# A change to a kernel

A Trainium2 kernel in raw Bass. Each change is traced through the code before it is run; then its result is given, and at the end why.

## The inputs

From the reference program:

~~~python
D_MODEL = 1024
BATCH = 1
SEQ = 2048
DEPTH = 1
MIX_WIDTH = D_MODEL
WIDTH_A = MIX_WIDTH // 2
WIDTH_B = MIX_WIDTH - WIDTH_A
HEADS_A = 4
HEAD_DIM_A = WIDTH_A // HEADS_A
GROUPS_B = 4
CHUNK = 128
CONV_K = 3
PLE_DIM = 256
EPS = 1e-6
SPLITS = [WIDTH_A, WIDTH_A, WIDTH_A, WIDTH_B, WIDTH_B, WIDTH_B, WIDTH_B]
PROJ_WIDTH = sum(SPLITS)
kernel_name = "hybrid_sgu_shortconv_ple_trunk"
_drawn_inputs = setup_inputs
def setup_inputs(seed: int = 0) -> dict:
    key = jax.random.key(seed)
    ks = jax.random.split(key, 16)
    f32 = jnp.float32
    x = jax.random.normal(ks[0], (BATCH, SEQ, D_MODEL), f32)
    p = jax.random.normal(ks[1], (DEPTH, BATCH, SEQ, PLE_DIM), f32)
    norm_g = 1.0 + 0.02 * jax.random.normal(ks[2], (DEPTH, D_MODEL), f32)
    w_in = jax.random.normal(ks[3], (DEPTH, D_MODEL, PROJ_WIDTH), f32) * D_MODEL ** -0.5
    ln_v_g = 1.0 + 0.02 * jax.random.normal(ks[4], (DEPTH, WIDTH_A), f32)
    ln_v_b = 0.02 * jax.random.normal(ks[5], (DEPTH, WIDTH_A), f32)
    w_s = 0.5 * jax.random.normal(ks[6], (DEPTH, HEADS_A, CHUNK, CHUNK), f32) * CHUNK ** -0.5
    b_s = 1.0 + 0.1 * jax.random.normal(ks[7], (DEPTH, HEADS_A, CHUNK), f32)
    conv_w = jax.random.normal(ks[8], (DEPTH, WIDTH_B, CONV_K), f32) * CONV_K ** -0.5
    w_out = jax.random.normal(ks[9], (DEPTH, MIX_WIDTH, D_MODEL), f32) * MIX_WIDTH ** -0.5
    ple_norm_g = 1.0 + 0.02 * jax.random.normal(ks[10], (DEPTH, D_MODEL), f32)
    w_ple_gate = jax.random.normal(ks[11], (DEPTH, D_MODEL, D_MODEL), f32) * D_MODEL ** -0.5
    w_ple_proj = 0.5 * jax.random.normal(ks[12], (DEPTH, PLE_DIM, D_MODEL), f32) * PLE_DIM ** -0.5
    final_g = 1.0 + 0.02 * jax.random.normal(ks[13], (D_MODEL,), f32)
    return {"x": x, "p": p, "norm_g": norm_g, "w_in": w_in, "ln_v_g": ln_v_g,
            "ln_v_b": ln_v_b, "w_s": w_s, "b_s": b_s, "conv_w": conv_w,
            "w_out": w_out, "ple_norm_g": ple_norm_g, "w_ple_gate": w_ple_gate,
            "w_ple_proj": w_ple_proj, "final_g": final_g}
def setup_inputs(seed=0):
    import zlib
    import numpy as np
    out = dict(_drawn_inputs(seed))
    spreads = {}
    factors = {'norm_g': 3.172,
     'ln_v_g': 64.0,
     'ln_v_b': 64.0,
     'ple_norm_g': 64.0,
     'final_g': 7.519,
     'p': 7.726,
     'b_s': 5.361,
     'w_ple_gate': 8.0,
     'w_ple_proj': 7.731}
    for name, (base, spread) in spreads.items():
        noise = np.random.default_rng([zlib.crc32(name.encode()), seed]).standard_normal(out[name].shape)
        drawn = base * np.exp(spread * noise) if base else spread * noise
        out[name] = __import__('jax').numpy.asarray(drawn.astype(out[name].dtype))
    for name, factor in factors.items():
        out[name] = (out[name] * factor).astype(out[name].dtype)
    return out
~~~

## The kernel

This version passes the check below.

~~~python
from contextlib import ExitStack
import concourse.bass as bass
from concourse import mybir
P = 128
HALF = 512
F32 = mybir.dt.float32
F32R = mybir.dt.float32r
I32 = mybir.dt.int32
BF16 = mybir.dt.bfloat16
ALU = mybir.AluOpType
ACT = mybir.ActivationFunctionType
EPS = 1e-6
RSQRT_MAGIC = 0x5F3759DF
NEWTON_ROUNDS = 3
V0, T0, O0, G0, UNITS = 0, 4, 28, 36, 46
Q = 4 * UNITS
PARTS = ("z_a", "u", "h", "gate_c", "gate_b", "z_b")
O_CHUNKS = ((4, 5), (6, 7), (0, 1), (2, 3))
def unit_kind(u):
    if u < T0:
        return "V", 0, u
    if u < O0:
        return "T", (u - T0) // 6, (u - T0) % 6
    if u < G0:
        return "O", (u - O0) // 4, (u - O0) % 4
    half, part = divmod(u - G0, 5)
    return ("P", half, 0) if part == 0 else ("G", half, part - 1)
READERS = (["act"] * 4 + ["dve", "dve", "act", "dve", "dve", "dve"] * 4 + ["dve"] * 8 + ["act"] * 16)
ACC_BANKS = 6
ACT_READS = READERS.count("act")
DVE_READS = READERS.count("dve")
def acc_index(u, tile):
    kind, a, part = unit_kind(u)
    if kind == "V":
        return tile
    if kind == "T":
        return u
    if kind == "O":
        return 28 + 4 * a + tile
    return 36 + 8 * a + (4 if kind == "G" else 0) + tile
def reads_through(n):
    return READERS[:n + 1].count(READERS[n])
JOBS_AFTER = {
    27: [("mix", 0, 0), ("mix", 1, 0)],
    28: [("mix", 2, 0), ("mix", 3, 0)],
    29: [("xt", 0, 0), ("xt", 0, 1)],
    30: [("pt", 0, 0), ("pt", 1, 0)],
    31: [("xt", 1, 0), ("xt", 1, 1)],
    32: [("x1t", 0, 0), ("x1t", 1, 0)],
    33: [("x1t", 2, 0), ("x1t", 3, 0)],
    36: [("x1t", 0, 1), ("x1t", 1, 1)],
    37: [("x1t", 2, 1), ("x1t", 3, 1)],
    41: [("xt", 2, 0), ("xt", 2, 1)],
    42: [("xt", 3, 0), ("xt", 3, 1)],
}
JOBS = sum(len(v) for v in JOBS_AFTER.values())
PRO_JOBS = 10
def jobs_of(last):
    return [(u, job) for u in sorted(JOBS_AFTER) for job in JOBS_AFTER[u] if not (last and job[0] == "xt")]
def build(nc, x, p, norm_g, w_in, ln_v_g, ln_v_b, w_s, b_s, conv_w, w_out, ple_norm_g, w_ple_gate,
          w_ple_proj, final_g, out):
    _, seq, d = x.shape
    width = ln_v_g.shape[1]
    heads, chunk = b_s.shape[1], b_s.shape[2]
    ple = p.shape[3]
    KC = d // P
    TILES = HALF // P
    BLOCKS = seq // HALF
    KP = ple // P
    assert (KC, TILES, heads, chunk, width, KP) == (8, 4, 4, P, HALF, 2)
    COLUMN0 = {"u": 0, "v": width, "z_a": 2 * width, "h": 3 * width, "gate_b": 4 * width,
               "gate_c": 5 * width, "z_b": 6 * width}
    x_tiles = x[0].rearrange("(b i p) d -> b i p d", i=TILES, p=P)
    x_block = x[0].rearrange("(b i p) d -> b p i d", i=TILES, p=P)
    p_block = p[0, 0].rearrange("(b i p) c -> b p i c", i=TILES, p=P)
    out_tiles = out[0].rearrange("(b i p) d -> b i p d", i=TILES, p=P)
    w_in_k = w_in[0].rearrange("(k p) n -> p k n", p=P)
    w_out_k = w_out[0].rearrange("(k p) n -> p k n", p=P)
    w_gate_k = w_ple_gate[0].rearrange("(k p) n -> p k n", p=P)
    w_proj_k = w_ple_proj[0].rearrange("(k p) n -> p k n", p=P)
    with ExitStack() as ctx:
        def sb(name, shape, dt):
            return ctx.enter_context(nc.sbuf_tensor(name, shape, dt))
        def sem(name):
            return ctx.enter_context(nc.semaphore(name))
        hn_hi = sb("hn_hi", [P, KC, HALF], F32R)
        hn_lo = sb("hn_lo", [P, KC, HALF], F32R)
        mix_hi = sb("mix_hi", [P, KC, HALF], F32R)
        mix_lo = sb("mix_lo", [P, KC, HALF], F32R)
        x1_hi = sb("x1_hi", [P, KC, HALF], F32R)
        x1_lo = sb("x1_lo", [P, KC, HALF], F32R)
        pt_hi = sb("pt_hi", [P, KP, HALF], F32R)
        pt_lo = sb("pt_lo", [P, KP, HALF], F32R)
        wst_hi = sb("wst_hi", [P, heads, P], F32R)
        wst_lo = sb("wst_lo", [P, heads, P], F32R)
        w_hi = sb("w_hi", [P, 2, 2 * HALF], F32R)
        w_lo = sb("w_lo", [P, 2, 2 * HALF], F32R)
        ones_r = sb("ones_r", [P, P], F32R)
        w_raw = sb("w_raw", [P, 2, 2 * HALF], F32)
        x_in = sb("x_in", [P, 2, d], F32)
        x_res = sb("x_res", [P, TILES, d], F32)
        norm_b = sb("norm_b", [P, d], F32)
        final_b = sb("final_b", [P, d], F32)
        uz = sb("uz", [P, TILES, HALF], F32)
        v_raw = sb("v_raw", [P, TILES, HALF], F32)
        mix_add = sb("mix_add", [P, heads, P], F32)
        p_nat = sb("p_nat", [P, TILES, ple], F32)
        ident = sb("ident", [P, P], F32)
        xc = sb("xc", [P, HALF + 2], F32)
        xc_tail = sb("xc_tail", [P, heads, 2], F32)
        conv = sb("conv", [P, HALF], F32)
        h_copy = sb("h_copy", [P, HALF], F32)
        gate = sb("gate", [P, 2, HALF], F32)
        branch = sb("branch", [P, 2, HALF], F32)
        square = sb("square", [P, d], BF16)
        ln_g_c = sb("ln_g_c", [P, heads], F32)
        ln_b_c = sb("ln_b_c", [P, heads], F32)
        conv_c = sb("conv_c", [P, heads, 3], F32)
        ple_c = sb("ple_c", [P, KC], F32)
        bn = sb("bn", [P, TILES, 6], F32)
        mean_var = sb("mean_var", [P, TILES, 2], F32)
        sums = sb("sums", [P, 16], F32)
        var = sb("var", [P, 16], F32)
        shifted = sb("shifted", [P, 16], I32)
        rstd = sb("rstd", [P, 16], F32)
        newton = sb("newton", [P, 16], F32)
        warm = sb("warm", [P, 2], F32)
        C_V, C_X, C_X1, C_X2 = 0, 4, 8, 12
        acc = ctx.enter_context(nc.psum_tensor("acc", [P, ACC_BANKS, HALF], F32))
        small = ctx.enter_context(nc.psum_tensor("small", [P, 2, HALF], F32))
        w_landed = [sem("w_landed0"), sem("w_landed1")]
        x_first_landed = [sem(f"x_first_landed{i}") for i in range(TILES)]
        x_in_landed = [sem("x_in_landed0"), sem("x_in_landed1")]
        x_res_landed = sem("x_res_landed")
        p_landed = sem("p_landed")
        norm_landed = sem("norm_landed")
        const_landed = sem("const_landed")
        out_stored = sem("out_stored")
        quarters = sem("quarters")
        mix_done = sem("mix_done")
        xt_done = sem("xt_done")
        pt_done = sem("pt_done")
        x1t_done = sem("x1t_done")
        wst_done = sem("wst_done")
        w_hi_ready = sem("w_hi_ready")
        acc_read_act = sem("acc_read_act")
        sigmoid_ready = sem("sigmoid_ready")
        branch_hi_ready = sem("branch_hi_ready")
        v_hi_ready = sem("v_hi_ready")
        small_hi_ready = sem("small_hi_ready")
        squares_done = sem("squares_done")
        w_lo_ready = sem("w_lo_ready")
        acc_read_dve = sem("acc_read_dve")
        small_read = sem("small_read")
        v_norm_ready = sem("v_norm_ready")
        v_lo_ready = sem("v_lo_ready")
        branch_ready = sem("branch_ready")
        branch_lo_ready = sem("branch_lo_ready")
        xn_ready = sem("xn_ready")
        x2_ready = sem("x2_ready")
        y_ready = sem("y_ready")
        rstd_ready = sem("rstd_ready")
        vec_step = sem("vec_step")
        ident_ready = sem("ident_ready")
        masked = sem("masked")
        pool_set = sem("pool_set")
        VEC_PRO, VEC_BLOCK = 23, 92
        EVENTS_PRO, EVENTS = 2, 5
        block = ctx.enter_context(nc.Block())
        def w_source(u):
            kind, a, part = unit_kind(u % UNITS)
            if kind == "V":
                return w_in_k[:, 2 * part:2 * part + 2, COLUMN0["v"]:COLUMN0["v"] + HALF]
            if kind == "T":
                c = COLUMN0[PARTS[part]] + a * P
                return w_in_k[:, :, c:c + P]
            cols = slice(a * HALF, (a + 1) * HALF)
            if kind == "O":
                k = O_CHUNKS[part][0]
                return w_out_k[:, k:k + 2, cols]
            if kind == "P":
                return w_proj_k[:, :, cols]
            return w_gate_k[:, 2 * part:2 * part + 2, cols]
        def w_view(t, u):
            k = KC if unit_kind(u % UNITS)[0] == "T" else 2
            return t[:, u % 2, :].rearrange("p (k n) -> p k n", k=k)
        def quarter(b, u, tile=3):
            return b * Q + 4 * u + tile + 1
        def event(b, e):
            return b * EVENTS + EVENTS_PRO + e + 1
        def over_blocks(eng, body):
            with eng.Fori(0, BLOCKS - 1) as b:
                body(b, False)
            body(BLOCKS - 1, True)
        @block.sync
        def _(sp):
            def load_w(b, u):
                if not (isinstance(b, int) and b == 0 and u < 2):
                    sp.wait_ge(w_lo_ready, b * UNITS + u - 1)
                sp.dma_start(w_view(w_raw, u), w_source(u)).then_inc(w_landed[u % 2], 16)
            sp.sem_inc(out_stored, 16 * TILES)
            for i in range(TILES):
                sp.dma_start(x_res[:, i, :], x_tiles[0, i]).then_inc(x_first_landed[i], 16)
                if i == 1:
                    load_w(0, 0)
                    sp.dma_start(norm_b[:, :], norm_g[0:1, :].to_broadcast([P, d])).then_inc(norm_landed, 16)
            load_w(0, 1)
            sp.dma_start(uz[:, 0, :].rearrange("t (h s) -> t h s", h=heads),
                         w_s[0].rearrange("h t s -> t h s")).then_inc(const_landed, 16)
            sp.dma_start(uz[:, 1, :], b_s.rearrange("l h t -> l (h t)").to_broadcast([P, heads * P])).then_inc(const_landed, 16)
            load_w(0, 2)
            with nc.allow_non_contiguous_dma(reason="a few hundred parameters, once"):
                sp.dma_start(ln_g_c[:, :], ln_v_g[0].rearrange("(h p) -> p h", p=P)).then_inc(const_landed, 16)
                sp.dma_start(ln_b_c[:, :], ln_v_b[0].rearrange("(h p) -> p h", p=P)).then_inc(const_landed, 16)
                sp.dma_start(conv_c[:, :, :], conv_w[0].rearrange("(h p) k -> p h k", p=P)).then_inc(const_landed, 16)
                sp.dma_start(ple_c[:, :], ple_norm_g[0].rearrange("(k p) -> p k", p=P)).then_inc(const_landed, 16)
            load_w(0, 3)
            sp.dma_start(final_b[:, :], final_g.rearrange("(l n) -> l n", l=1).to_broadcast([P, d])).then_inc(const_landed, 16)
            load_w(0, 4)
            def body(b, last):
                for u in range(5, UNITS if last else UNITS + 5):
                    load_w(b, u)
                    if u == 12:
                        sp.wait_ge(out_stored, (b + 1) * (16 * TILES))
                        sp.wait_ge(xt_done, b * 8 + 8)
                        sp.dma_start(x_res[:, :, :], x_block[b]).then_inc(x_res_landed, 16)
                        sp.dma_start(p_nat[:, :, :], p_block[b]).then_inc(p_landed, 16)
                    if u == 5 and not last:
                        for i in (0, 1):
                            sp.wait_ge(xt_done, b * 8 + 6 + 2 * i)
                            sp.dma_start(x_in[:, i, :], x_tiles[b + 1, i]).then_inc(x_in_landed[i], 16)
                    if u in (31, 33) and not last:
                        i = 2 if u == 31 else 3
                        sp.wait_ge(xt_done, b * 8 + 8 + 2 * (i - 1))
                        sp.dma_start(x_in[:, i % 2, :], x_tiles[b + 1, i]).then_inc(x_in_landed[i % 2], 16)
                for i in range(TILES):
                    sp.wait_ge(y_ready, b * TILES + i + 1)
                    sp.dma_start(out_tiles[b, i], x_res[:, i, :]).then_inc(out_stored, 16)
            over_blocks(sp, body)
            sp.wait_ge(out_stored, (BLOCKS + 1) * TILES * 16)
        @block.gpsimd
        def _(pool):
            pool.memset(warm[:, 0:1], 0.0).then_inc(pool_set, 1)
            pool.memset(ident[:, :], 0.0).then_inc(pool_set, 1)
            pool.memset(xc_tail[:, :, :], 0.0).then_inc(pool_set, 1)
            pool.wait_ge(pool_set, 3)
            pool.affine_select(out=ident[:, :], in_=ident[:, :], compare_op=ALU.not_equal, fill=1.0, base=0,
                               pattern=[[-1, P]], channel_multiplier=1).then_inc(ident_ready, 1)
            for u in (0, 1):
                pool.wait_ge(w_hi_ready, u + 1)
                pool.tensor_tensor(w_lo[:, u, :], w_raw[:, u, :], w_hi[:, u, :].bitcast(F32),
                                   ALU.subtract).then_inc(w_lo_ready, 1)
            pool.wait_ge(const_landed, 16 * 7)
            wsn = uz[:, 0, :].rearrange("t (h s) -> t h s", h=heads)
            pool.affine_select(out=wsn, in_=wsn, compare_op=ALU.is_ge, fill=0.0, base=0,
                               pattern=[[0, heads], [-1, P]], channel_multiplier=1).then_inc(masked, 1)
        @block.tensor
        def _(pe):
            def product(ps, left_hi, left_lo, right_hi, right_lo, first, last):
                pe.matmul(ps, left_hi, right_hi, start=first, stop=False)
                pe.matmul(ps, left_hi, right_lo, start=False, stop=False)
                return pe.matmul(ps, left_lo, right_hi, start=False, stop=last)
            def wait_bank(b, n):
                if n >= ACC_BANKS:
                    m = n - ACC_BANKS
                    if READERS[m] == "act":
                        pe.wait_ge(acc_read_act, b * ACT_READS + ACT_READS + reads_through(m))
                    else:
                        pe.wait_ge(acc_read_dve, b * DVE_READS + reads_through(m))
                else:
                    m = max(i for i in range(len(READERS)) if i % ACC_BANKS == n)
                    pe.wait_ge(acc_read_act, b * ACT_READS + reads_through(m))
            def unit(b, u, tiles=range(TILES)):
                kind, a, part = unit_kind(u)
                pe.wait_ge(w_lo_ready, b * UNITS + u + 1)
                hi, lo = w_view(w_hi, u), w_view(w_lo, u)
                if kind == "T":
                    n = acc_index(u, 0)
                    wait_bank(b, n)
                    for k in range(KC):
                        ins = product(acc[:, n % ACC_BANKS, :], hi[:, k, :], lo[:, k, :],
                                      hn_hi[:, k, :], hn_lo[:, k, :], k == 0, k == KC - 1)
                        if k % 2:
                            ins.then_inc(quarters, 1)
                    return
                left_hi, left_lo, k0, first, last = {
                    "V": (hn_hi, hn_lo, 2 * part, part == 0, part == 3),
                    "O": (mix_hi, mix_lo, O_CHUNKS[part][0], part == 0, part == 3),
                    "P": (pt_hi, pt_lo, 0, True, True),
                    "G": (x1_hi, x1_lo, 2 * part, part == 0, part == 3),
                }[kind]
                for i in tiles:
                    n = acc_index(u, i)
                    if first:
                        wait_bank(b, n)
                    for kk in range(2):
                        k, t = k0 + kk, slice(i * P, (i + 1) * P)
                        ins = product(acc[:, n % ACC_BANKS, :], left_hi[:, k, t], left_lo[:, k, t],
                                      hi[:, kk, :], lo[:, kk, :], first and kk == 0, last and kk == 1)
                    ins.then_inc(quarters, 1)
            def transposes(bank, sources, done):
                for n, s in enumerate(sources):
                    ins = pe.transpose(small[:, bank, n * P:(n + 1) * P], s, ident[:, :])
                ins.then_inc(done, 1)
            def first_xt(i):
                pe.wait_ge(xn_ready, i + 1)
                for half in range(2):
                    if i:
                        pe.wait_ge(small_read, 2 * i + half - 1)
                    transposes(half, [x_res[:, i, (4 * half + k) * P:(4 * half + k + 1) * P] for k in range(4)], xt_done)
            def first_v(i):
                pe.wait_ge(small_read, 2 * i + 2)
                unit(0, 0, (i,))
            pe.wait_ge(ident_ready, 1)
            first_xt(0)
            first_xt(1)
            first_v(0)
            first_xt(2)
            first_v(1)
            first_xt(3)
            first_v(2)
            first_v(3)
            pe.wait_ge(masked, 1)
            transposes(0, [uz[:, 0, h * P:(h + 1) * P] for h in range(heads)], wst_done)
            pe.wait_ge(small_read, 9)
            pe.matmul(small[:, 1, :], ones_r[:, :], wst_hi[:, :, :], start=True, stop=False)
            pe.matmul(small[:, 1, :], ones_r[:, :], wst_lo[:, :, :], start=False, stop=True).then_inc(wst_done, 1)
            def body(b, last):
                index = {job: n for n, (_, job) in enumerate(jobs_of(last))}
                def small_count(job):
                    return b * JOBS + PRO_JOBS + index[job] + 1
                for u in range(1, UNITS if last else UNITS + 1):
                    if u == UNITS:
                        pe.wait_ge(small_read, b * JOBS + PRO_JOBS + JOBS)
                        unit(b + 1, 0)
                        continue
                    kind, a, part = unit_kind(u)
                    if kind == "O" and a == 0:
                        pe.wait_ge(branch_lo_ready, b * 8 + 2 * (part + 1))
                    if kind == "P" and a == 0:
                        pe.wait_ge(small_read, small_count(("pt", 1, 0)))
                    if kind == "G" and a == 0 and part in (0, 2):
                        pe.wait_ge(small_read, small_count(("x1t", 3, part // 2)))
                    unit(b, u)
                    for job in JOBS_AFTER.get(u, ()):
                        if job not in index:
                            continue
                        what, i, half = job
                        n = index[job]
                        pe.wait_ge(small_read, b * JOBS + PRO_JOBS + n - 1)
                        if what == "mix":
                            pe.wait_ge(v_lo_ready, b * TILES + TILES)
                            for c in range(TILES):
                                hs = slice(i * P, (i + 1) * P)
                                ins = product(small[:, n % 2, c * P:(c + 1) * P], x1_hi[:, c, hs], x1_lo[:, c, hs],
                                              wst_hi[:, i, :], wst_lo[:, i, :], True, True)
                            ins.then_inc(mix_done, 1)
                        elif what == "xt":
                            pe.wait_ge(xn_ready, b * TILES + TILES + i + 1)
                            xt_bank = n % 2
                            transposes(xt_bank, [x_in[:, i % 2, (4 * half + k) * P:(4 * half + k + 1) * P]
                                                 for k in range(4)], xt_done)
                        elif what == "pt":
                            pe.wait_ge(p_landed, b * 16 + 16)
                            transposes(n % 2, [p_nat[:, t, i * P:(i + 1) * P] for t in range(TILES)], pt_done)
                        else:
                            pe.wait_ge(acc_read_dve, b * DVE_READS + reads_through(28 + 4 * half + i))
                            transposes(n % 2, [x_res[:, i, (4 * half + k) * P:(4 * half + k + 1) * P]
                                               for k in range(4)], x1t_done)
            over_blocks(pe, body)
        @block.scalar
        def _(act):
            act.sem_inc(acc_read_act, ACT_READS)
            def sigmoid_table():
                act.activation(warm[:, 1:2], warm[:, 0:1], ACT.Sigmoid)
            def split_hi(b, u):
                act.wait_ge(w_landed[u % 2], (b * (UNITS // 2) + u // 2 + 1) * 16)
                if not (isinstance(b, int) and b == 0 and u < 2):
                    act.wait_ge(quarters, b * Q + 4 * (u - 1))
                if unit_kind(u % UNITS)[0] == "G":
                    k = 2 * unit_kind(u)[2]
                    for kk in range(2):
                        ins = act.activation(w_view(w_hi, u)[:, kk, :], w_view(w_raw, u)[:, kk, :], ACT.Copy,
                                             scale=ple_c[:, k + kk:k + kk + 1])
                else:
                    ins = act.activation(w_hi[:, u % 2, :], w_raw[:, u % 2, :], ACT.Copy)
                ins.then_inc(w_hi_ready, 1)
            def squares(source, col, done):
                if done is not None:
                    act.wait_ge(squares_done, done)
                act.activation(square[:, :], source, ACT.Square, accum_out=sums[:, col:col + 1]).then_inc(squares_done, 1)
            def small_hi(bank, target):
                k = target.shape[1]
                act.activation(target, small[:, bank, :].rearrange("p (k n) -> p k n", k=k),
                               ACT.Copy).then_inc(small_hi_ready, 1)
            def hn_part(t, i, half):
                return t[:, 4 * half:4 * half + 4, i * P:(i + 1) * P]
            act.wait_ge(pool_set, 1)
            sigmoid_table()
            for i in range(TILES):
                act.wait_ge(x_first_landed[i], 16)
                squares(x_res[:, i, :], C_X + i, i or None)
                if i % 2:
                    split_hi(0, i // 2)
            for i in range(TILES):
                for half in range(2):
                    act.wait_ge(xt_done, 2 * i + half + 1)
                    small_hi(half, hn_part(hn_hi, i, half))
            act.wait_ge(wst_done, 1)
            small_hi(0, wst_hi[:, :, :])
            for u in range(2, 5):
                split_hi(0, u)
            PRO_HI, HI_JOBS = 9, JOBS - heads
            def body(b, last):
                jobs = jobs_of(last)
                sigmoid_table()
                for slot in range(4, 50):
                    if not last or slot + 1 < UNITS:
                        split_hi(b, slot + 1)
                    kind, a, part = unit_kind(slot - 1) if slot <= UNITS else ("end", 0, 0)
                    if slot == 4:
                        for i in range(TILES):
                            act.wait_ge(quarters, quarter(b, 3, i))
                            act.activation(v_raw[:, i, :], acc[:, acc_index(3, i) % ACC_BANKS, :], ACT.Copy).then_inc(acc_read_act, 1)
                    if kind == "T":
                        bank = acc[:, acc_index(slot - 1, 0) % ACC_BANKS, :]
                        what = PARTS[part]
                        if what in ("z_a", "z_b"):
                            g = 0 if what == "z_a" else 1
                            act.wait_ge(quarters, quarter(b, slot - 1))
                            if a:
                                if g == 0:
                                    act.wait_ge(acc_read_dve, b * DVE_READS + 5 * (a - 1) + 2)
                                else:
                                    act.wait_ge(branch_ready, b * 8 + a)
                            act.activation(gate[:, g, :], bank, ACT.Sigmoid).then_inc(sigmoid_ready, 1)
                        if what == "u":
                            act.wait_ge(v_norm_ready, b * TILES + a + 1)
                            act.activation(x1_hi[:, a, :], v_raw[:, a, :], ACT.Copy).then_inc(v_hi_ready, 1)
                        if what == "h":
                            act.wait_ge(quarters, quarter(b, slot - 1))
                            if a:
                                act.wait_ge(acc_read_dve, b * DVE_READS + 5 * (a - 1) + 3)
                            act.activation(h_copy[:, :], bank, ACT.Copy).then_inc(acc_read_act, 1)
                        if what == "z_b":
                            act.wait_ge(branch_ready, b * 8 + a + 1)
                            act.activation(mix_hi[:, 4 + a, :], branch[:, a % 2, :], ACT.Copy).then_inc(branch_hi_ready, 1)
                    if kind == "P":
                        for i in range(TILES):
                            act.wait_ge(quarters, quarter(b, slot - 1, i))
                            if a:
                                act.wait_ge(x2_ready, b * 8 + i + 1)
                            act.activation(uz[:, i, :], acc[:, acc_index(slot - 1, i) % ACC_BANKS, :],
                                           ACT.Copy).then_inc(acc_read_act, 1)
                    if kind == "G" and part == 3:
                        if a == 0:
                            act.wait_ge(rstd_ready, event(b, 1 if last else 3))
                        for i in range(TILES):
                            act.wait_ge(quarters, quarter(b, slot - 1, i))
                            if 4 * a + i >= 2:
                                act.wait_ge(x2_ready, b * 8 + 4 * a + i - 1)
                            act.activation(gate[:, i % 2, :], acc[:, acc_index(slot - 1, i) % ACC_BANKS, :],
                                           ACT.Sigmoid, scale=rstd[:, C_X1 + i:C_X1 + i + 1]).then_inc(acc_read_act, 1)
                    for n, (u, (what, i, half)) in enumerate(jobs):
                        if u != slot - 1:
                            continue
                        if what == "mix":
                            act.wait_ge(branch_ready, b * 8 + 4 + i + 1)
                            act.activation(mix_hi[:, i, :], branch[:, i % 2, :], ACT.Copy).then_inc(branch_hi_ready, 1)
                        elif what == "xt":
                            act.wait_ge(xt_done, b * 8 + 8 + 2 * i + half + 1)
                            small_hi(n % 2, hn_part(hn_hi, i, half))
                        elif what == "pt":
                            act.wait_ge(pt_done, b * KP + i + 1)
                            small_hi(n % 2, pt_hi[:, i:i + 1, :])
                        else:
                            act.wait_ge(x1t_done, b * 8 + 4 * half + i + 1)
                            small_hi(n % 2, hn_part(x1_hi, i, half))
                    if slot == 8 and not last:
                        for i in (0, 1):
                            act.wait_ge(x_in_landed[i], (b * 2 + 1) * 16)
                            squares(x_in[:, i, :], C_X + i, b * 12 + 4 + i)
                    if slot == 34 and not last:
                        for i in (2, 3):
                            act.wait_ge(x_in_landed[i % 2], (b * 2 + 2) * 16)
                            squares(x_in[:, i % 2, :], C_X + i, b * 12 + 4 + i)
                    if slot == 37:
                        for i in range(TILES):
                            act.wait_ge(acc_read_dve, b * DVE_READS + 25 + i)
                            squares(x_res[:, i, :], C_X1 + i, b * 12 + 4 + (0 if last else 4) + i)
                    if slot == 47:
                        for i in range(TILES):
                            act.wait_ge(x2_ready, b * 8 + 4 + i + 1)
                            squares(x_res[:, i, :], C_X2 + i, b * 12 + 4 + (4 if last else 8) + i)
            over_blocks(act, body)
        @block.vector
        def _(dve):
            steps = [0]
            def mark(ins):
                steps[0] += 1
                ins.then_inc(vec_step, 1)
            def step(b, ins):
                mark(ins)
                wait_steps(b)
            def wait_steps(b):
                if b is None:
                    dve.wait_ge(vec_step, steps[0])
                else:
                    dve.wait_ge(vec_step, b * VEC_BLOCK + VEC_PRO + steps[0])
            def split_lo(b, u):
                dve.wait_ge(w_hi_ready, b * UNITS + u + 1)
                if unit_kind(u % UNITS)[0] == "G":
                    k = 2 * unit_kind(u)[2]
                    for kk in range(2):
                        ins = dve.scalar_tensor_tensor(
                            out=w_view(w_lo, u)[:, kk, :], in0=w_view(w_raw, u)[:, kk, :],
                            scalar=ple_c[:, k + kk:k + kk + 1], in1=w_view(w_hi, u)[:, kk, :].bitcast(F32),
                            op0=ALU.mult, op1=ALU.subtract)
                else:
                    ins = dve.tensor_tensor(w_lo[:, u % 2, :], w_raw[:, u % 2, :],
                                            w_hi[:, u % 2, :].bitcast(F32), ALU.subtract)
                ins.then_inc(w_lo_ready, 1)
            def small_lo(bank, hi, lo):
                k = lo.shape[1]
                dve.tensor_tensor(lo, small[:, bank, :].rearrange("p (k n) -> p k n", k=k),
                                  hi.bitcast(F32), ALU.subtract).then_inc(small_read, 1)
            def hn_part(t, i, half):
                return t[:, 4 * half:4 * half + 4, i * P:(i + 1) * P]
            def mean_squares(b, c0, c1):
                step(b, dve.tensor_scalar(var[:, c0:c1], sums[:, c0:c1], 1.0 / d, EPS, ALU.mult, ALU.add))
            def rsqrt(b, c0, c1):
                y, v, t = (m[:, c0:c1] for m in (rstd, var, newton))
                step(b, dve.tensor_scalar(shifted[:, c0:c1], v.bitcast(I32), 1, None, ALU.logical_shift_right))
                step(b, dve.tensor_scalar(y.bitcast(I32), shifted[:, c0:c1], -1.0, float(RSQRT_MAGIC),
                                          ALU.mult, ALU.add))
                for r in range(NEWTON_ROUNDS):
                    step(b, dve.scalar_tensor_tensor(out=t, in0=y, scalar=-0.5, in1=y, op0=ALU.mult, op1=ALU.mult))
                    step(b, dve.tensor_tensor(t, t, v, ALU.mult))
                    ins = dve.scalar_tensor_tensor(out=y, in0=t, scalar=1.5, in1=y, op0=ALU.add, op1=ALU.mult)
                    if r < NEWTON_ROUNDS - 1:
                        step(b, ins)
                ins.then_inc(rstd_ready, 1)
            def normalise_x(tile, i):
                dve.scalar_tensor_tensor(out=tile, in0=tile, scalar=rstd[:, C_X + i:C_X + i + 1], in1=norm_b[:, :],
                                         op0=ALU.mult, op1=ALU.mult).then_inc(xn_ready, 1)
            def first_lo(i):
                for half in range(2):
                    dve.wait_ge(small_hi_ready, 2 * i + half + 1)
                    small_lo(half, hn_part(hn_hi, i, half), hn_part(hn_lo, i, half))
            step(None, dve.memset(ones_r[:, :].bitcast(F32), 1.0))
            for pair in range(2):
                c0 = C_X + 2 * pair
                dve.wait_ge(squares_done, 2 * pair + 2)
                mean_squares(None, c0, c0 + 2)
                rsqrt(None, c0, c0 + 2)
                if pair == 0:
                    dve.wait_ge(norm_landed, 16)
                dve.wait_ge(rstd_ready, pair + 1)
                normalise_x(x_res[:, 2 * pair, :], 2 * pair)
                normalise_x(x_res[:, 2 * pair + 1, :], 2 * pair + 1)
                first_lo(2 * pair)
                if pair:
                    first_lo(3)
                else:
                    first_lo(1)
            dve.wait_ge(w_lo_ready, 2)
            dve.wait_ge(small_hi_ready, 9)
            small_lo(0, wst_hi[:, :, :], wst_lo[:, :, :])
            for u in range(2, 5):
                split_lo(0, u)
                if u == 2:
                    dve.wait_ge(wst_done, 2)
                    dve.wait_ge(const_landed, 16 * 7)
                    for h in range(heads):
                        ins = dve.scalar_tensor_tensor(
                            out=mix_add[:, h, :], in0=small[:, 1, h * P:(h + 1) * P], scalar=ln_b_c[:, h:h + 1],
                            in1=uz[:, 1, h * P:(h + 1) * P], op0=ALU.mult, op1=ALU.add)
                    ins.then_inc(small_read, 1)
            assert steps[0] == VEC_PRO
            PRO_HI, HI_JOBS = 9, JOBS - heads
            def body(b, last):
                steps[0] = 0
                jobs = jobs_of(last)
                for slot in range(4, 50):
                    if not last or slot + 1 < UNITS:
                        split_lo(b, slot + 1)
                    kind, a, part = unit_kind(slot - 1) if slot <= UNITS else ("end", 0, 0)
                    if slot == 4:
                        for i in range(TILES):
                            dve.wait_ge(acc_read_act, b * ACT_READS + ACT_READS + i + 1)
                            if i:
                                wait_steps(b)
                            mark(dve.bn_stats(bn[:, i, :], v_raw[:, i, :]))
                            if i:
                                mark(dve.bn_aggr(mean_var[:, i - 1, :], bn[:, i - 1, :]))
                        wait_steps(b)
                        mark(dve.tensor_scalar(var[:, C_V:C_V + 3], mean_var[:, 0:3, 1], EPS, None, ALU.add))
                        mark(dve.bn_aggr(mean_var[:, 3, :], bn[:, 3, :]))
                        wait_steps(b)
                        step(b, dve.tensor_scalar(var[:, C_V + 3:C_V + 4], mean_var[:, 3:4, 1], EPS, None, ALU.add))
                        rsqrt(b, C_V, C_V + 4)
                    if kind == "T":
                        bank = acc[:, acc_index(slot - 1, 0) % ACC_BANKS, :]
                        reads = b * DVE_READS + 5 * a
                        what = PARTS[part]
                        dve.wait_ge(quarters, quarter(b, slot - 1)) if what != "h" else None
                        if what == "z_a":
                            dve.wait_ge(sigmoid_ready, b * 8 + 2 * a + 1)
                            dve.tensor_tensor(gate[:, 0, :], bank, gate[:, 0, :], ALU.mult).then_inc(acc_read_dve, 1)
                        if what == "u":
                            dve.wait_ge(acc_read_dve, reads + 1)
                            dve.tensor_tensor(uz[:, a, :], bank, gate[:, 0, :], ALU.mult).then_inc(acc_read_dve, 1)
                            if a == 0:
                                dve.wait_ge(rstd_ready, event(b, 0))
                            dve.tensor_scalar(v_raw[:, a, :], v_raw[:, a, :], mean_var[:, a, 0:1],
                                              rstd[:, C_V + a:C_V + a + 1], ALU.subtract, ALU.mult).then_inc(v_norm_ready, 1)
                            dve.wait_ge(v_norm_ready, b * TILES + a + 1)
                            dve.wait_ge(v_hi_ready, b * TILES + a + 1)
                            dve.tensor_tensor(x1_lo[:, a, :], v_raw[:, a, :], x1_hi[:, a, :].bitcast(F32),
                                              ALU.subtract).then_inc(v_lo_ready, 1)
                        if what == "gate_c":
                            step(b, dve.tensor_copy(xc[:, 0:2], xc_tail[:, a, :]))
                            dve.wait_ge(acc_read_act, b * ACT_READS + ACT_READS + 4 + a + 1)
                            dve.tensor_tensor(xc[:, 2:], bank, h_copy[:, :], ALU.mult).then_inc(acc_read_dve, 1)
                            dve.wait_ge(acc_read_dve, reads + 3)
                            step(b, dve.tensor_scalar(conv[:, :], xc[:, 0:HALF], conv_c[:, a, 0:1], None, ALU.mult))
                            for k in (1, 2):
                                step(b, dve.scalar_tensor_tensor(out=conv[:, :], in0=xc[:, k:k + HALF],
                                                                 scalar=conv_c[:, a, k:k + 1], in1=conv[:, :],
                                                                 op0=ALU.mult, op1=ALU.add))
                            step(b, dve.tensor_copy(xc_tail[:, a, :], xc[:, HALF:HALF + 2]))
                        if what == "gate_b":
                            dve.tensor_tensor(conv[:, :], bank, conv[:, :], ALU.mult).then_inc(acc_read_dve, 1)
                        if what == "z_b":
                            dve.wait_ge(sigmoid_ready, b * 8 + 2 * a + 2)
                            dve.tensor_tensor(gate[:, 1, :], bank, gate[:, 1, :], ALU.mult).then_inc(acc_read_dve, 1)
                            dve.wait_ge(acc_read_dve, reads + 5)
                            dve.tensor_tensor(branch[:, a % 2, :], gate[:, 1, :], conv[:, :], ALU.mult).then_inc(branch_ready, 1)
                            dve.wait_ge(branch_ready, b * 8 + a + 1)
                            dve.wait_ge(branch_hi_ready, b * 8 + a + 1)
                            dve.tensor_tensor(mix_lo[:, 4 + a, :], branch[:, a % 2, :], mix_hi[:, 4 + a, :].bitcast(F32),
                                              ALU.subtract).then_inc(branch_lo_ready, 1)
                    if kind == "O" and part == 3:
                        if a == 0:
                            dve.wait_ge(x_res_landed, b * 16 + 16)
                        for i in range(TILES):
                            dve.wait_ge(quarters, quarter(b, slot - 1, i))
                            xh = x_res[:, i, a * HALF:(a + 1) * HALF]
                            dve.tensor_tensor(xh, acc[:, acc_index(slot - 1, i) % ACC_BANKS, :], xh, ALU.add).then_inc(acc_read_dve, 1)
                    if kind == "G" and part == 3:
                        for i in range(TILES):
                            dve.wait_ge(acc_read_act, b * ACT_READS + ACT_READS + 12 + 8 * a + i + 1)
                            step(b, dve.tensor_tensor(uz[:, i, :], gate[:, i % 2, :], uz[:, i, :], ALU.mult))
                            xh = x_res[:, i, a * HALF:(a + 1) * HALF]
                            dve.tensor_tensor(xh, uz[:, i, :], xh, ALU.add).then_inc(x2_ready, 1)
                    hi_jobs = 0
                    for n, (u, (what, i, half)) in enumerate(jobs):
                        if u == slot - 1:
                            if what == "mix":
                                br = branch[:, i % 2, :]
                                dve.wait_ge(mix_done, b * heads + i + 1)
                                dve.scalar_tensor_tensor(
                                    out=br.rearrange("p (c t) -> p c t", c=TILES),
                                    in0=small[:, n % 2, :].rearrange("p (c t) -> p c t", c=TILES),
                                    scalar=ln_g_c[:, i:i + 1],
                                    in1=mix_add[:, i:i + 1, :].to_broadcast([P, TILES, P]),
                                    op0=ALU.mult, op1=ALU.add).then_inc(small_read, 1)
                                dve.wait_ge(small_read, b * JOBS + PRO_JOBS + n + 1)
                                dve.tensor_tensor(br, br, uz[:, i, :], ALU.mult).then_inc(branch_ready, 1)
                                dve.wait_ge(branch_ready, b * 8 + 4 + i + 1)
                                dve.wait_ge(branch_hi_ready, b * 8 + 4 + i + 1)
                                dve.tensor_tensor(mix_lo[:, i, :], br, mix_hi[:, i, :].bitcast(F32),
                                                  ALU.subtract).then_inc(branch_lo_ready, 1)
                            else:
                                dve.wait_ge(small_hi_ready, b * HI_JOBS + PRO_HI + hi_jobs + 1)
                                if what == "pt":
                                    small_lo(n % 2, pt_hi[:, i:i + 1, :], pt_lo[:, i:i + 1, :])
                                else:
                                    th, tl = (hn_hi, hn_lo) if what == "xt" else (x1_hi, x1_lo)
                                    small_lo(n % 2, hn_part(th, i, half), hn_part(tl, i, half))
                        if what != "mix":
                            hi_jobs += 1
                    if not last:
                        if slot in (11, 35):
                            c0 = C_X if slot == 11 else C_X + 2
                            dve.wait_ge(squares_done, b * 12 + 4 + (2 if slot == 11 else 4))
                            mean_squares(b, c0, c0 + 2)
                            rsqrt(b, c0, c0 + 2)
                        if slot in (29, 30, 40, 41):
                            i = {29: 0, 30: 1, 40: 2, 41: 3}[slot]
                            if i in (0, 2):
                                dve.wait_ge(rstd_ready, event(b, 1 + i // 2))
                            normalise_x(x_in[:, i % 2, :], i)
                    if slot == 38:
                        dve.wait_ge(squares_done, b * 12 + 4 + (4 if last else 8))
                        mean_squares(b, C_X1, C_X1 + 4)
                        rsqrt(b, C_X1, C_X1 + 4)
                    if slot == 47:
                        dve.wait_ge(squares_done, b * 12 + 4 + (8 if last else 12))
                        mean_squares(b, C_X2, C_X2 + 4)
                        rsqrt(b, C_X2, C_X2 + 4)
                    if slot == 49:
                        dve.wait_ge(rstd_ready, event(b, 2 if last else 4))
                        for i in range(TILES):
                            dve.scalar_tensor_tensor(out=x_res[:, i, :], in0=x_res[:, i, :],
                                                     scalar=rstd[:, C_X2 + i:C_X2 + i + 1], in1=final_b[:, :],
                                                     op0=ALU.mult, op1=ALU.mult).then_inc(y_ready, 1)
                if not last:
                    assert steps[0] == VEC_BLOCK, steps[0]
            over_blocks(dve, body)
_INS = ["x", "p", "norm_g", "w_in", "ln_v_g", "ln_v_b", "w_s", "b_s", "conv_w", "w_out", "ple_norm_g",
        "w_ple_gate", "w_ple_proj", "final_g"]
def kernel(**inputs):
    import numpy as _np
    import concourse.bacc as _bacc
    from concourse import mybir as _mybir
    from concourse.bass_utils import run_bass_kernel_spmd as _run
    nc = _bacc.Bacc("TRN2", target_bir_lowering=False, num_devices=1)
    arrays, args = {}, []
    for name in _INS:
        a = _np.ascontiguousarray(inputs[name])
        arrays[f"in_{name}_dram"] = a
        args.append(nc.dram_tensor(f"in_{name}_dram", a.shape, _mybir.dt.from_np(a.dtype), kind="ExternalInput").ap())
    out = nc.dram_tensor("out_dram", inputs["x"].shape, _mybir.dt.float32, kind="ExternalOutput").ap()
    build(nc, *args, out)
    r = _run(nc, [arrays], core_ids=[0])
    return r.results[0]["out_dram"]
~~~

## The check

Each version is built for the chip and then run in the instruction-level simulator with its race detector on. The run must end, and the outputs must be finite and agree with the reference within bounds. A version can fail by a data race, a semaphore race, a deadlock, NaN or inf, wrong values, a read of memory that it has not written, or a refusal by the build. The simulator fills memory that was never written with NaN and refuses most reads of bytes that still belong to an earlier tile.

## Change 1, to the kernel above

~~~diff
--- before.py
+++ after.py
@@ -216,16 +216,17 @@
                 sp.dma_start(ple_c[:, :], ple_norm_g[0].rearrange("(k p) -> p k", p=P)).then_inc(const_landed, 16)
             load_w(0, 3)
             sp.dma_start(final_b[:, :], final_g.rearrange("(l n) -> l n", l=1).to_broadcast([P, d])).then_inc(const_landed, 16)
-            load_w(0, 4)
+            for u in range(4, 8):
+                load_w(0, u)
             def body(b, last):
-                for u in range(5, UNITS if last else UNITS + 5):
+                for u in range(8, UNITS if last else UNITS + 8):
                     load_w(b, u)
                     if u == 12:
                         sp.wait_ge(out_stored, (b + 1) * (16 * TILES))
                         sp.wait_ge(xt_done, b * 8 + 8)
                         sp.dma_start(x_res[:, :, :], x_block[b]).then_inc(x_res_landed, 16)
                         sp.dma_start(p_nat[:, :, :], p_block[b]).then_inc(p_landed, 16)
-                    if u == 5 and not last:
+                    if u == 8 and not last:
                         for i in (0, 1):
                             sp.wait_ge(xt_done, b * 8 + 6 + 2 * i)
                             sp.dma_start(x_in[:, i, :], x_tiles[b + 1, i]).then_inc(x_in_landed[i], 16)
@@ -448,9 +449,7 @@
                     if kind == "P":
                         for i in range(TILES):
                             act.wait_ge(quarters, quarter(b, slot - 1, i))
-                            if a:
-                                act.wait_ge(x2_ready, b * 8 + i + 1)
-                            act.activation(uz[:, i, :], acc[:, acc_index(slot - 1, i) % ACC_BANKS, :],
+                            act.activation((uz, v_raw)[a][:, i, :], acc[:, acc_index(slot - 1, i) % ACC_BANKS, :],
                                            ACT.Copy).then_inc(acc_read_act, 1)
                     if kind == "G" and part == 3:
                         if a == 0:
@@ -476,7 +475,7 @@
                         else:
                             act.wait_ge(x1t_done, b * 8 + 4 * half + i + 1)
                             small_hi(n % 2, hn_part(x1_hi, i, half))
-                    if slot == 8 and not last:
+                    if slot == 10 and not last:
                         for i in (0, 1):
                             act.wait_ge(x_in_landed[i], (b * 2 + 1) * 16)
                             squares(x_in[:, i, :], C_X + i, b * 12 + 4 + i)
@@ -650,9 +649,10 @@
                     if kind == "G" and part == 3:
                         for i in range(TILES):
                             dve.wait_ge(acc_read_act, b * ACT_READS + ACT_READS + 12 + 8 * a + i + 1)
-                            step(b, dve.tensor_tensor(uz[:, i, :], gate[:, i % 2, :], uz[:, i, :], ALU.mult))
+                            pp = (uz, v_raw)[a][:, i, :]
+                            step(b, dve.tensor_tensor(pp, gate[:, i % 2, :], pp, ALU.mult))
                             xh = x_res[:, i, a * HALF:(a + 1) * HALF]
-                            dve.tensor_tensor(xh, uz[:, i, :], xh, ALU.add).then_inc(x2_ready, 1)
+                            dve.tensor_tensor(xh, pp, xh, ALU.add).then_inc(x2_ready, 1)
                     hi_jobs = 0
                     for n, (u, (what, i, half)) in enumerate(jobs):
                         if u == slot - 1:
@@ -681,13 +681,12 @@
                         if what != "mix":
                             hi_jobs += 1
                     if not last:
-                        if slot in (11, 35):
+                        if slot in (11, 39):
                             c0 = C_X if slot == 11 else C_X + 2
                             dve.wait_ge(squares_done, b * 12 + 4 + (2 if slot == 11 else 4))
                             mean_squares(b, c0, c0 + 2)
                             rsqrt(b, c0, c0 + 2)
-                        if slot in (29, 30, 40, 41):
-                            i = {29: 0, 30: 1, 40: 2, 41: 3}[slot]
+                        for i in {17: (0,), 23: (1,), 40: (2, 3)}.get(slot, ()):
                             if i in (0, 2):
                                 dve.wait_ge(rstd_ready, event(b, 1 + i // 2))
                             normalise_x(x_in[:, i % 2, :], i)
~~~

### Trace

1. The hunks, in order.
- Sync prologue: `load_w(0, 4)` becomes loads for u = 4..7. The body range becomes 8..UNITS+8 (8..UNITS in the last block). The `x_in` tile 0/1 load moves from u == 5 to u == 8. Touches `w_raw`, `w_landed`, `x_in`, `x_in_landed`.
- Scalar, kind "P": the target is `(uz, v_raw)[a]`, and the `x2_ready` wait for a = 1 is gone.
- Scalar: squares of `x_in` tiles 0/1 move from slot 8 to slot 10.
- Vector, kind "G" part 3: `pp` is `uz` or `v_raw`.
- Vector: the rsqrt of columns C_X+2, C_X+3 moves from slot 35 to 39. Normalising moves from slots 29, 30, 40, 41 to 17, 23, 40, 40. Touches `rstd`, `rstd_ready`, `xn_ready`, `x_in`.

2. Can the deeper weight prefetch deadlock? In the prologue, `load_w(0, 7)` waits `w_lo_ready` >= 6, meaning unit 5 is split. That happens in slot 4 of block 0, where `split_hi(0, 5)` needs quarters 16, that is units 0..3. None of these needs unit 6 or 7. At the end of a non-last block, `load_w(b, 53)` waits b*46+52, meaning unit 5 of block b+1, split in that block's slot 4. Body b splits only through unit 50, so the sync queue sits there before its `y_ready` stores. Slot 4 of block b+1 needs units 0..3 of that block, `hn`, the weights of unit 51 (loaded two steps earlier) and free banks, and none of these needs `out_stored`. The next `x_res` load sits at u == 12, behind the stores on the same queue. The cycle does not form.

3. Is `w_raw` safe? Unit 53 uses half 1, last held by unit 51. The wait for 52 means `split_lo` of unit 51 finished, and that op itself waited on `w_hi_ready`. Both readers are done.

4. Does the moved `x_in` load meet its readers? At u == 8 it waits `xt_done` b*8+6 and b*8+8. For b = 0 these are the prologue's transposes 6 and 8; for b >= 1 the count b*8+6 covers both halves of tile 2 of the earlier block, and b*8+8 covers tile 3. Loads for u = 9, 10, 11 follow on that queue. The squares at slot 10 come after `split_hi(b, 11)` and wait `x_in_landed`. Vector's slot 11 waits for two more squares, produced at slot 10 before Scalar enters slot 11. The `squares_done` order (tiles 0, 1, then 2, 3, then x1) is unchanged.

5. Is `v_raw` free when Scalar writes it at slot 42 (unit 41, a = 1)? Its block readers are the "u" parts: the Scalar copy to `x1_hi` and Vector's normalise and `x1_lo` subtraction. Those Vector ops precede the z_b branch products, and Scalar waits `branch_ready` through b*8+8 for the mix copies. PE also waits `v_lo_ready` b*4+4 before mix jobs, whose results feed those branches. That closes the overwrite. Vector then reads `v_raw` after `acc_read_act` reaches ACT_READS + 12 + 8 + i + 1; the block's Scalar reads are V 4, h 4, P 4, G 4, P 4, G 4, so the 20+i+1 count is G half 1, after the P copies. The next block writes `v_raw` at slot 4, and Scalar at slot 47 has already waited `x2_ready` b*8+8.

6. Did the removed `x2_ready` wait protect `gate` as well? For a = 1, i = 0 the gate copy waits `x2_ready` b*8+3, which covers i = 2 of half 0, the last user of `gate[:, 0]`. For i = 1 it waits 4, covering i = 3. The gate buffers have their own guard. `uz` is no longer rewritten in half 1.

7. Early normalising of tiles 0 and 1: slot 17 waits `event(b, 1)` = 5b+4. The prologue gives 2, slot 4 the third and slot 11 the fourth for b = 0, so the count covers the tile 0/1 rsqrt. Slot 23 comes after that wait. Squares had finished reading `x_in` before slot 11. PE's `xt` jobs after unit 29 wait `xn_ready` only.

8. Now the late pair. Which `rstd_ready` increment does tile 2's wait need? In a non-last block Vector's order was V (slot 4), tiles 0/1 (11), tiles 2/3 (35), x1 (38), x2 (47). After the change it is V, tiles 0/1, x1 (38), tiles 2/3 (39), x2. The order swaps. For b = 0 the counts are 3, 4, 5 at x1, 6 at tiles 2/3.
At slot 40, i = 2 runs `dve.wait_ge(rstd_ready, event(b, 1 + i // 2))` = `event(0, 2)` = 5. That value is reached by x1's increment at slot 38. The increment of the tiles 2/3 rsqrt is the sixth.

9. Does anything else order that last rsqrt write before the read? In `rsqrt` the final round's `ins` skips `step`, so it carries only `.then_inc(rstd_ready, 1)`. Slot 40 then issues `split_lo(b, 41)`: a wait on `w_hi_ready` and one `tensor_tensor`. The `w_hi_ready` value comes from Scalar, which waits `quarters` of unit 39 and weights; neither depends on the slot 39 rsqrt. Unit 39 is G part 2, so no Vector work with a `vec_step` wait occurs, and JOBS_AFTER has no 39 entry. Next is `normalise_x(x_in[:, 0, :], 2)`, which reads `rstd[:, C_X + 2:C_X + 3]` as a per-partition scalar, then tile 3.
So a Vector write is followed by a Vector read of the same bytes with no wait reaching the write. The Trainium skill's page "VectorE: DVE Perf Modes" says the drain does not make a same-engine read-after-write safe and that such a scalar operand was read stale; it also measured that one intervening DVE op removed the staleness. Here `split_lo` intervenes, so stale values may never appear, but that measured effect is not a semaphore order. The kernel's own `bn_aggr` is separated from its `bn_stats` by another op and still waits.

10. Does Scalar suffer from the swap? At slot 41 it waits `event(b, 3)`, now the tiles 2/3 increment, which follows x1. That is stronger than required. In the last block only V, x1, x2 occur, and the events match. VEC_BLOCK stays 92, since the moved call has the same steps.

11. Weighing: prefetch, `v_raw` reuse and early normalising close. The remaining fault is the unordered `rstd` columns C_X+2 and C_X+3 at slot 40, present in every non-last block. Values would probably come out right given in-order issue and the intervening op, so the race detector is expected to report it first.

Verdict before the run: it fails with a data race (chance of passing: 7 in 100).

### Result

The version failed with a data race.

~~~text
RaceCondition: Single-core race (core 0)
READ(rstd) without proper synchronization with prior op WRITE(rstd) which is DVE instruction #234, but this READ is only synchronized with DVE instructions through #233.
Prior Instruction I-5387 : DVE TensorScalarPtr wait:S[vec_step]>=R[DVE_tmp_5384] out=[dt.float32@rstd_set+6:[[16, 128], [1, 2]]] in=[dt.float32@newton_set+6:[[16, 128], [1, 2]], 1.5, dt.float32@rstd_set+6:[[16, 128], [1, 2]]] op0=AluOpType.add reverse0=False op1=AluOpType.mult reverse1=False apply_transpose=False is_tensor_scalar_addr=False is_scalar_tensor_tensor=True is_tensor_tensor_scan=False negate_second_output=False  update:S[rstd_ready]++1
Current Instruction I-5395 : DVE TensorScalarPtr wait:S[rstd_ready]>=R[DVE_tmp_5392] out=[dt.float32@x_in_set:[[2048, 128], [1, 1024]]] in=[dt.float32@x_in_set:[[2048, 128], [1, 1024]], dt.float32@rstd_set+6:[[16, 128], [1, 1]], dt.float32@norm_b_set:[[1024, 128], [1, 1024]]] op0=AluOpType.mult reverse0=False op1=AluOpType.mult reverse1=False apply_transpose=False is_tensor_scalar_addr=False is_scalar_tensor_tensor=True is_tensor_tensor_scan=False negate_second_output=False  update:S[xn_ready]++1
~~~

## Trying a fix

Steps 8 and 9 found this: I-5387 is the last rstd write of the slot 39 rsqrt (column 6, C_X + 2), and I-5395 is normalise_x for tile 2. Its wait, event(b, 1 + i // 2), stops at x1's increment. The repair must count event(b, 3).

~~~diff
--- before.py
+++ after.py
@@ -689,5 +689,5 @@
                         for i in {17: (0,), 23: (1,), 40: (2, 3)}.get(slot, ()):
                             if i in (0, 2):
-                                dve.wait_ge(rstd_ready, event(b, 1 + i // 2))
+                                dve.wait_ge(rstd_ready, event(b, 1 + i))
                             normalise_x(x_in[:, i % 2, :], i)
                     if slot == 38:
~~~

For i = 0 the wait stays event(b, 1), the slot 11 increment. For i = 2 it becomes event(b, 3), which is 6 in block 0: exactly the slot 39 increment, already issued on the same engine, so no deadlock. Tile 3 follows that wait. Scalar's event(b, 3) and the final event(b, 4) keep their counts. The remaining risk is a fault in the deeper prefetch or the v_raw reuse; both close when traced. Chance of passing: 92 in 100.

The patched version passed the check.

The run confirms the counts: `event(b, 1 + i)` puts the reads of columns 6 and 7 behind their writes. It cures the fault and keeps every part of the change. The pass covers prefetch, `v_raw` reuse and early normalising together; none was run alone, and the patched version was not run on a chip. One other place could be mended: Scalar's `event(b, 3)` now waits for the late pair, while x1 needs only `event(b, 2)`.

## Why change 1 failed

The deciding rule behind the message: a DVE read of bytes that an earlier DVE instruction wrote needs a wait that reaches that write, or an explicit drain between the two. `rstd_ready` is only a count, and on its last round `rsqrt` skips `step`, so no `vec_step` wait covers that write either. In the kernel before the change slot 35 preceded slot 38, so in block 0 count 5 was the increment of the tiles 2/3 rsqrt itself.

The VectorE page also says the drain does not make such a read safe, but measured that one intervening DVE op removes staleness. `split_lo(b, 41)` intervenes, so a chip would likely read right values; not run.

The trace in hindsight. Step 8 decided it by recounting `rstd_ready`, and step 9 closed the other ways the write could be ordered. Step 9's `split_lo(b, 41)` is unit 41, kind "P", so it is one `tensor_tensor`, as stated.

Step 7 is false in a detail: "PE's `xt` jobs after unit 29 wait `xn_ready` only". Every job first runs `pe.wait_ge(small_read, b * JOBS + PRO_JOBS + n - 1)`, so `small_read` is waited on too. The verdict does not depend on it.

Step 5's list of `v_raw` readers leaves out the `bn_stats` reads at slot 4. Vector waits on their `vec_step` counts before it normalises, so they are done long before slot 42 and the step's conclusion stands.

The other counts recompute: 6 and 52 for `w_lo_ready`, `x2_ready` 3 and 4, 24 Scalar reads, 5b+4 and 5b+6. No step rests on left-out lines. The patched version's pass agrees with the closed doubts on prefetch, `v_raw` reuse and early normalising: the patch leaves the lines of the first two alone, and for the third it edits the shared wait line but keeps its value for i = 0.

To carry over. When a change reorders producers that share one counting semaphore, recount which increment each waited value now means, including for a reader on the producer's own engine.
